# A change to a kernel

A Trainium2 kernel in Tile. Each change is traced through the code before it is run; then its result is given, and at the end why.

## The inputs

From the reference program:

~~~python
D_MODEL = 1024
BATCH = 1
SEQ = 256
DEPTH = 2
CTX_LEN = 256
GRID_W = 64
ATT_HEADS = 8
ATT_KV_HEADS = 2
ATT_GROUP = ATT_HEADS // ATT_KV_HEADS
ATT_HEAD_DIM = 64
WINDOW = 128
ATT_BLOCK = 128
BAND_SIDE = WINDOW // ATT_BLOCK
ROPE_BASE = 10000.0
ML_HEADS = 4
ML_DK = 64
ML_DV = 128
ML_CONV_W = 3
HG_HEADS = 4
HG_DK = 64
HG_DV = 128
CHUNK = 64
D_FF = ((8 * D_MODEL // 3 + 127) // 128) * 128
N_BRANCH = 3
N_SUB = 3
N_MOD = 3 * N_SUB
EPS = 1e-6
ATT_Q = ATT_HEADS * ATT_HEAD_DIM
ATT_KV = ATT_KV_HEADS * ATT_HEAD_DIM
ML_QK = ML_HEADS * ML_DK
ML_V = ML_HEADS * ML_DV
HG_K = HG_HEADS * HG_DK
HG_V = HG_HEADS * HG_DV
COLUMN_SIZES = (ATT_Q, ATT_KV, ATT_KV,
                ML_QK, ML_QK, ML_V, ML_V, 2 * ML_HEADS, 2 * ML_HEADS,
                HG_K, HG_K, HG_K, HG_V, HG_V,
                N_BRANCH * D_MODEL)
D_IN = sum(COLUMN_SIZES)
kernel_name = "hybrid_swa_mlstm_hgrn2_diffusion_block"
_drawn_inputs = setup_inputs
def setup_inputs(seed: int = 0) -> dict:
    key = jax.random.key(seed)
    ks = jax.random.split(key, 24)
    f32 = jnp.float32
    def nrm(k, shape, scale):
        return jax.random.normal(k, shape, f32) * scale
    return {
        "x": nrm(ks[0], (BATCH, SEQ, D_MODEL), 1.0),
        "c": nrm(ks[1], (BATCH, D_MODEL), 1.0),
        "ctx": nrm(ks[2], (BATCH, CTX_LEN, D_MODEL), 1.0),
        "c_ctx": nrm(ks[3], (D_MODEL,), 1.0),
        "w_ada": nrm(ks[4], (DEPTH, D_MODEL, N_MOD * D_MODEL), 0.5 * D_MODEL ** -0.5),
        "b_ada": nrm(ks[5], (DEPTH, N_MOD * D_MODEL), 0.02),
        "norm_pre": 1.0 + nrm(ks[6], (DEPTH, N_SUB, D_MODEL), 0.02),
        "norm_post": 1.0 + nrm(ks[7], (DEPTH, N_SUB, D_MODEL), 0.02),
        "ffn_w1": nrm(ks[8], (DEPTH, 2, D_MODEL, D_FF), D_MODEL ** -0.5),
        "ffn_w3": nrm(ks[9], (DEPTH, 2, D_MODEL, D_FF), D_MODEL ** -0.5),
        "ffn_w2": nrm(ks[10], (DEPTH, 2, D_FF, D_MODEL), D_FF ** -0.5),
        "w_in": nrm(ks[11], (DEPTH, D_MODEL, D_IN), D_MODEL ** -0.5),
        "att_sink": nrm(ks[12], (DEPTH, ATT_HEADS), 0.5),
        "ml_conv": nrm(ks[13], (DEPTH, ML_CONV_W, 2 * ML_QK), ML_CONV_W ** -0.5),
        "ml_f_bias": jnp.linspace(3.0, 6.0, ML_HEADS, dtype=f32) + nrm(ks[14], (DEPTH, 2, ML_HEADS), 0.1),
        "ml_norm": 1.0 + nrm(ks[15], (DEPTH, ML_V), 0.02),
        "hg_lb_logits": nrm(ks[16], (DEPTH, HG_K), 0.1),
        "hg_norm": 1.0 + nrm(ks[17], (DEPTH, HG_V), 0.02),
        "w_branch_att": nrm(ks[18], (DEPTH, ATT_Q, D_MODEL), ATT_Q ** -0.5),
        "w_branch_ml": nrm(ks[19], (DEPTH, ML_V, D_MODEL), ML_V ** -0.5),
        "w_branch_hg": nrm(ks[20], (DEPTH, HG_V, D_MODEL), HG_V ** -0.5),
        "w_out": nrm(ks[21], (DEPTH, D_MODEL, D_MODEL), D_MODEL ** -0.5),
    }
def setup_inputs(seed=0):
    import zlib
    import numpy as np
    out = dict(_drawn_inputs(seed))
    spreads = {}
    factors = {'norm_pre': 3.966,
     'norm_post': 5.436,
     'att_sink': 8.0,
     'ml_norm': 8.0,
     'hg_lb_logits': 8.0,
     'hg_norm': 8.0}
    for name, (base, spread) in spreads.items():
        noise = np.random.default_rng([zlib.crc32(name.encode()), seed]).standard_normal(out[name].shape)
        drawn = base * np.exp(spread * noise) if base else spread * noise
        out[name] = __import__('jax').numpy.asarray(drawn.astype(out[name].dtype))
    for name, factor in factors.items():
        out[name] = (out[name] * factor).astype(out[name].dtype)
    return out
~~~

## The kernel

This version passes the check below. Parts that the changes do not touch are left out, as marked.

~~~python
import numpy as np
import concourse.bacc as bacc
import concourse.bass as bass
import concourse.tile as tile
from concourse import mybir
from concourse.bass_utils import run_bass_kernel_spmd
F32 = mybir.dt.float32
F32R = mybir.dt.float32r
I32 = mybir.dt.int32
U8 = mybir.dt.uint8
AF = mybir.ActivationFunctionType
ALU = mybir.AluOpType
AX = mybir.AxisListType
PSUM = bass.MemoryType.PSUM
D = 1024
KD = 8
LX = 256
LC = 256
T = LC + LX
DFF = 2816
KF = DFF // 128
DEPTH = 2
EPS = 1e-6
GRID_W = 64
ROPE_BASE = 10000.0
OFF_AQ, OFF_AK, OFF_MQ, OFF_MV, OFF_MO = 0, 512, 768, 1280, 1792
OFF_GATE, OFF_HQ, OFF_HF, OFF_HI, OFF_HG, OFF_BR = 2304, 2320, 2576, 3088, 3600, 4112
C_ID, C_SEL, C_M = 0, 128, 130
NCONST = 386
R_MLN, R_HGN, R_CONV = 0, 8, 16
XS = (256, 512, 0)
CS = (0, 256, 1)
NSLAB = 30
NCAR = 17
NRAW, NHI = 3, 4
ACC, BX, MX = 3, 2, 3
FIN = ((11, 1, 10, 1), (4, 0, 8, 0), (4, 0, 12, 1), (0, 0, 0, 0))
MIXB = (8, 4)
def consts():
    cf = np.zeros((128, NCONST), np.float32)
    i = np.arange(128)
    cf[:, C_ID:C_ID + 128] = np.eye(128)
    cf[:, C_M:C_M + 128] = np.where(i[None, :] <= i[:, None], 0.0, -1e30)
    cf[:, C_M + 128:C_M + 256] = np.where(i[None, :] >= i[:, None], 0.0, -1e30)
    for s in range(2):
        cf[:, C_SEL + s] = (i % 32 == s)
    rows = LX // GRID_W
    row = np.repeat(np.arange(rows, dtype=np.float32), GRID_W)
    col = np.tile(np.arange(GRID_W, dtype=np.float32), rows)
    inv = (np.float32(ROPE_BASE) ** (-np.arange(16, dtype=np.float32) / np.float32(16))).astype(np.float32)
    dp = i % 64
    pos = np.where((dp < 32)[:, None], row[None, :], col[None, :]).astype(np.float32)
    ang = (pos * inv[dp % 16][:, None]).astype(np.float32)
    sgn = np.where(dp % 32 < 16, -1.0, 1.0)[:, None]
    cos = np.cos(ang.astype(np.float64)).astype(np.float32)
    sin = (np.sin(ang.astype(np.float64)) * sgn).astype(np.float32)
    rope = np.stack([cos * np.float32(0.125), sin * np.float32(0.125), cos, sin], axis=1).astype(np.float32)
    lv = np.zeros((128, 7, 128), np.float32)
    for n in range(7):
        h = 1 << n
        lv[:, n, :] = (i[:, None] // (2 * h) == i[None, :] // (2 * h)) & (i[:, None] // h != i[None, :] // h)
    return cf, lv, rope
def body(tc, I, out, dbg=None):
    nc = tc.nc
    with tc.tile_pool(name="cst", bufs=1) as cst, \
            tc.tile_pool(name="slab", bufs=NSLAB) as slabp, \
            tc.tile_pool(name="tmp", bufs=4) as tmpp, \
            tc.tile_pool(name="sm", bufs=8) as smp, \
            tc.tile_pool(name="stg", bufs=3) as stg, \
            tc.tile_pool(name="acc", bufs=ACC, space=PSUM) as accp, \
            tc.tile_pool(name="bx", bufs=BX, space=PSUM) as bxp, \
            tc.tile_pool(name="mx", bufs=MX, space=PSUM) as mxp:
        cnt = [0]
        def nm(p):
            cnt[0] += 1
            return f"{p}{cnt[0]}"
        def slab(dt=F32, shape=(128, 2, 512)):
            return slabp.tile(list(shape), dt, name=nm("s"), tag="s")
        def tmp(shape=(128, 512)):
            return tmpp.tile(list(shape), F32, name=nm("t"), tag="t")
        def tmb(shape=(128, 512)):
            return tmpp.tile(list(shape), F32, name=nm("u"), tag="u")
        def small(shape, dt=F32):
            return smp.tile(list(shape), dt, name=nm("m"), tag="m")
        def acc(shape=(128, 512)):
            return accp.tile(list(shape), F32, name=nm("a"), tag="a")
        def bx(shape=(128, 512)):
            return bxp.tile(list(shape), F32, name=nm("b"), tag="b")
        def mx(shape=(128, 512)):
            return mxp.tile(list(shape), F32, name=nm("x"), tag="x")
        def mark(label):
            if dbg is not None:
                dbg.append((label, nc.cur_bb.bb.instructions[-1].name))
        def cap(t, p0, np_, base, dims):
            v = t[p0:p0 + np_]
            return bass.AP(v.tensor, v.offset + base, [list(v.ap[0])] + [list(d) for d in dims])
        mm = nc.tensor.matmul
        V = nc.vector
        S = nc.scalar
        G = nc.gpsimd
        cf = cst.tile([128, C_M], F32, name="cf")
        nc.sync.dma_start(cf, I["cf"][:, 0:C_M])
        idr = cst.tile([128, 128], F32R, name="idr")
        mkr = cst.tile([128, 2, 128], F32R, name="mkr")
        lvm = cst.tile([128, 7, 128], U8, name="lvm")
        ident = cf[:, C_ID:C_ID + 128]
        ones = cst.tile([128, 1], F32, name="ones")
        V.memset(ones, 1.0)
        one1 = ones[:, 0:1]
        XT = cst.tile([128, KD, T], F32, name="XT")
        mods = [cst.tile([128, 72, 2], F32, name=f"mod{l}") for l in range(DEPTH)]
        nsink = cst.tile([128, DEPTH, 8], F32, name="nsink")
        fbias = cst.tile([64, DEPTH], F32, name="fbias")
        sc = cst.tile([128, KD, 32], F32, name="sc")
        lbc = cst.tile([128, 2, 2], F32, name="lbc")
        par = {}
        def rows_to_cols(parts, n, name, dma):
            t = tmp((128, 128))
            for r0, cnt_, src in parts:
                dma(t[r0:r0 + cnt_], src)
            ps = mx((128, n))
            nc.tensor.transpose(ps, t[:n, :], ident[:n, :n])
            c = cst.tile([128, n], F32, name=name)
            V.tensor_copy(c, ps)
            return c
        def setup_cond():
            c = rows_to_cols([(0, 8, I["c"].rearrange("b (k p) -> (b k) p", p=128)),
                              (8, 8, I["c_ctx"].rearrange("(k p) -> k p", p=128))], 16, "cc", nc.sync.dma_start)
            V.memset(sc, 0.0)
            S.activation(sc[:, :, 0:2], c.rearrange("p (s k) -> p k s", s=2), AF.Silu)
            par["b0"] = rows_to_cols([(0, 72, I["b_ada"][0].rearrange("(k p) -> k p", p=128))], 72, "pb0", nc.scalar.dma_start)
            par["pre"] = rows_to_cols([(0, 48, I["norm_pre"].rearrange("l s (k p) -> (l s k) p", p=128))], 48, "ppre",
                                      nc.scalar.dma_start)
        def setup_params():
            q = nc.gpsimd
            dma = q.dma_start
            par["post"] = rows_to_cols([(0, 48, I["norm_post"].rearrange("l s (k p) -> (l s k) p", p=128))], 48, "ppost", dma)
            par["b1"] = rows_to_cols([(0, 72, I["b_ada"][1].rearrange("(k p) -> k p", p=128))], 72, "pb1", dma)
            par["mix"] = rows_to_cols([(0, 8, I["ml_norm"].rearrange("l (k p) -> (l k) p", p=128)),
                                       (8, 8, I["hg_norm"].rearrange("l (k p) -> (l k) p", p=128)),
                                       (16, 24, I["ml_conv"].rearrange("l w (k p) -> (l w k) p", p=128)),
                                       (40, 4, I["hg_lb_logits"].rearrange("l (k p) -> (l k) p", p=128))], 44, "pmix", dma)
            lraw = slab(shape=(128, 7, 128))
            dma(lraw, I["lv"])
            V.tensor_copy(lvm, lraw)
            mraw = tmp((128, 256))
            dma(mraw, I["cf"][:, C_M:NCONST])
            V.tensor_copy(idr, ident)
            V.tensor_copy(mkr, mraw.rearrange("p (a b) -> p a b", a=2))
            for l in range(DEPTH):
                dma(nsink[:, l, :], I["att_sink"][l:l + 1, :].to_broadcast([128, 8]))
            V.tensor_scalar(nsink, nsink, -1.0, None, op0=ALU.mult)
            V.memset(fbias, 0.0)
            for l in range(DEPTH):
                for d in range(2):
                    dma(fbias[32 * d:32 * d + 4, l:l + 1], I["ml_f_bias"][l, d].rearrange("(h o) -> h o", o=1))
            lg = par["mix"][:, 40:44]
            a, b = lg[:, 0:2], lg[:, 2:4]
            m, ea, eb = small((128, 2)), small((128, 2)), small((128, 2))
            V.tensor_tensor(m, a, b, op=ALU.max)
            V.tensor_tensor(ea, a, m, op=ALU.subtract)
            V.tensor_tensor(eb, b, m, op=ALU.subtract)
            S.activation(ea, ea, AF.Exp)
            S.activation(eb, eb, AF.Exp)
            V.tensor_tensor(m, ea, eb, op=ALU.add)
            V.reciprocal(m, m)
            V.tensor_tensor(ea, ea, m, op=ALU.mult)
            V.tensor_tensor(eb, eb, m, op=ALU.mult)
            V.tensor_tensor(eb, ea, eb, op=ALU.add)
            V.tensor_tensor(lbc[:, 0, :], eb, ea, op=ALU.subtract)
            V.tensor_scalar(lbc[:, 1, :], lbc[:, 0, :], -1.0, 1.0, op0=ALU.mult, op1=ALU.add)
        def load_tokens():
            src = [I["ctx"][0, 0:128], I["ctx"][0, 128:256], I["x"][0, 0:128], I["x"][0, 128:256]]
            tiles = []
            for a in src:
                t = slab(shape=(128, 1024))
                nc.sync.dma_start(t, a)
                tiles.append(t)
            for d in range(KD):
                ps = acc()
                for b in range(4):
                    nc.tensor.transpose(ps[:, 128 * b:128 * b + 128], tiles[b][:, 128 * d:128 * d + 128], ident)
                if d % 2:
                    V.tensor_copy(XT[:, d, :], ps)
                else:
                    S.copy(XT[:, d, :], ps)
        def raw_load(src, nk, t=None):
            if t is None:
                t = stg.tile([128, 4, 256], F32, name=nm("raw"), tag="raw", bufs=NRAW)
            nc.sync.dma_start(t[:, :nk], src.rearrange("(k p) c -> p k c", p=128))
            return t
        def unit(src, nk, hold=False, eng=None):
            res = []
            for b in range(0, nk, 4):
                n = min(4, nk - b)
                raw = raw_load(src[128 * b:128 * (b + n)], n)
                if hold:
                    hi, lo = slab(F32R, (128, 4, 256)), slab(F32R, (128, 4, 256))
                else:
                    hi = stg.tile([128, 4, 256], F32R, name=nm("wh"), tag="wh", bufs=NHI)
                    lo = stg.tile([128, 4, 256], F32R, name=nm("wl"), tag="wl", bufs=NHI)
                S.copy(hi[:, :n], raw[:, :n])
                (eng or V).tensor_tensor(lo[:, :n], raw[:, :n], hi[:, :n].bitcast(F32), op=ALU.subtract)
                res += [(hi[:, i], lo[:, i]) for i in range(n)]
            return res
        def mm3(ps, w, c0, h, a, b, first, last):
            n = len(w)
            for i in range(n):
                hi, lo = w[i]
                hi, lo = hi[:, c0:c0 + 128], lo[:, c0:c0 + 128]
                mm(ps, hi, h[i][:, 0, a:b], start=first and i == 0, stop=False)
                mm(ps, hi, h[i][:, 1, a:b], start=False, stop=False)
                mm(ps, lo, h[i][:, 0, a:b], start=False, stop=last and i == n - 1)
        def mod_load(l, u, own):
            return [raw_load(I["w_ada"][l, 512 * i:512 * i + 512, 256 * u:256 * u + 256], 4,
                             slab(shape=(128, 4, 256)) if own else None) for i in range(2)]
        def mod_unit(l, u, own=False):
            raw = mod_load(l, u, own)
            with tc.high_priority():
                mod_mm(l, u, raw, V.tensor_copy)
        def mod_mm(l, u, raw, copy):
            if True:
                bank = mx()
                ps = bank[:, 0:256]
                for k in range(KD):
                    j = 32 * (k % 4)
                    mm(ps[j:j + 32, :], sc[:, k, :], raw[k // 4][:, k % 4, :], start=k < 4, stop=k >= 4, tile_position=(0, j))
                sb = tmp((128, 256))
                copy(sb, ps)
                p2 = bank[:, 256:260].rearrange("p (i s) -> p i s", i=2)
                for i in range(2):
                    mm(p2[:, i, :], sb[:, 128 * i:128 * i + 128], cf[:, C_SEL:C_SEL + 2], start=True, stop=True)
                V.tensor_tensor(mods[l][:, 2 * u:2 * u + 2, :], p2, par[f"b{l}"][:, 2 * u:2 * u + 2, None].to_broadcast([128, 2, 2]),
                                op=ALU.add)
        def gvec(name, r0, n):
            return par[name][:, r0:r0 + n, None].to_broadcast([128, n, 2])
        def pre_cols(l, j, d0, n):
            A = small((128, n, 2))
            V.scalar_tensor_tensor(A, mods[l][:, 24 * j + 8 + d0:24 * j + 8 + d0 + n, :], 1.0, gvec("pre", 8 * (3 * l + j) + d0, n),
                                   op0=ALU.add, op1=ALU.mult)
            return A
        def post_cols(l, j, w):
            g = small((128, 8, 2))
            V.scalar_tensor_tensor(g, mods[l][:, 24 * j + 16:24 * j + 24, :], w, gvec("post", 8 * (3 * l + j), 8),
                                   op0=ALU.mult, op1=ALU.mult)
            return g
        def rsqrt_cols(ps, n, scale):
            t, i1, y, b = small((128, n)), small((128, n), I32), small((128, n)), small((128, n))
            V.tensor_scalar(t, ps, scale, EPS, op0=ALU.mult, op1=ALU.add)
            V.tensor_scalar(i1, t.bitcast(I32), 1, None, op0=ALU.logical_shift_right)
            V.tensor_scalar(y.bitcast(I32), i1, -1.0, float(0x5F3759DF), op0=ALU.mult, op1=ALU.add)
            V.tensor_scalar(t, t, -0.5, None, op0=ALU.mult)
            for _ in range(3):
                V.tensor_tensor(b, y, y, op=ALU.mult)
                V.tensor_tensor(b, b, t, op=ALU.mult)
                V.scalar_tensor_tensor(y, b, 1.5, y, op0=ALU.add, op1=ALU.mult)
            return y
        def row_bcast(y, j0, nb, ps):
            for b in range(nb):
                mm(ps[:, 128 * b:128 * b + 128], y[:, j0 + b:j0 + b + 1].to_broadcast([128, 128]), ident, start=True, stop=True)
        def col_sums(ps, j0, sq, nb, first, last):
            for b in range(nb):
                mm(ps[:, j0 + b:j0 + b + 1], sq[:, 128 * b:128 * b + 128], one1, start=first and b == 0, stop=last and b == nb - 1)
        class Pre:
            def __init__(self, l, j):
                self.l, self.j = l, j
                self.h = [None] * KD
                self.A = None
            def chunk(self, d, A, st, r):
                lo, hi, s = st
                if self.h[d] is None:
                    self.h[d] = slab(F32R)
                h, B = self.h[d], mods[self.l][:, 24 * self.j + d, s:s + 1]
                u = tmp((128, 256))
                V.scalar_tensor_tensor(u, XT[:, d, lo:hi], A[:, s:s + 1], r, op0=ALU.mult, op1=ALU.mult)
                S.activation(h[:, 0, lo:hi], u, AF.Identity, bias=B, scale=1.0)
                V.scalar_tensor_tensor(h[:, 1, lo:hi], u, B, h[:, 0, lo:hi].bitcast(F32), op0=ALU.add, op1=ALU.subtract)
            def run(self, st, r):
                if self.A is None:
                    self.A = pre_cols(self.l, self.j, 0, KD)
                for d in range(KD):
                    self.chunk(d, self.A[:, d, :], st, r)
        def square_sum(dst, a, b, eng):
            S.activation(dst[:, a:b], XT[:, 0, a:b], AF.Square)
            for d in range(1, KD):
                q = tmp()
                S.activation(q[:, a:b], XT[:, d, a:b], AF.Square)
                eng.tensor_tensor(dst[:, a:b], dst[:, a:b], q[:, a:b], op=ALU.add)
        class Post:
            def __init__(self, l, j, w, streams):
                self.mk = (l, j, w)
                self.streams = streams
                self.cs = {}
            def begin(self, y, st):
                self.y = y
                self.aY, self.aG, self.aX, self.SX = st
                a, b = self.streams[0][0], self.streams[-1][1]
                square_sum(self.SX, a, b, G)
                R = smp.tile([128, KD, 2, 3], F32, name=nm("R"), tag="R", bufs=2)
                g = post_cols(*self.mk)
                V.memset(R[:, :, :, 0:1], 1.0)
                V.tensor_copy(R[:, :, :, 2], g)
                V.tensor_tensor(R[:, :, :, 1], g, g, op=ALU.mult)
                self.R = R
            def chunk(self, d, ps, sts):
                R = self.R
                y = self.y(d)
                a, b = sts[0][0], sts[-1][1]
                for lo, hi, s in sts:
                    S.activation(y[:, lo:hi], ps[:, lo:hi], AF.Copy, scale=R[:, d, s, 2:3])
                if d < 6:
                    qy, qg, qx = (self.aY, self.aG, self.aX) if d == 0 else (tmb(), tmp(), tmb())
                    S.activation(qy[:, a:b], ps[:, a:b], AF.Square)
                    for lo, hi, s in sts:
                        S.activation(qg[:, lo:hi], ps[:, lo:hi], AF.Square, scale=R[:, d, s, 2:3])
                    V.tensor_tensor(qx[:, a:b], XT[:, d, a:b], y[:, a:b], op=ALU.mult)
                    if d:
                        for acc_, q, e in ((self.aY, qy, V), (self.aG, qg, G), (self.aX, qx, G)):
                            e.tensor_tensor(acc_[:, a:b], acc_[:, a:b], q[:, a:b], op=ALU.add)
                    return
                for lo, hi, s in sts:
                    qy, qx = tmp((128, 256)), tmb((128, 256))
                    S.activation(qy, ps[:, lo:hi], AF.Square)
                    V.tensor_tensor(qx, ps[:, lo:hi], XT[:, d, lo:hi], op=ALU.mult)
                    if d == 6:
                        cs = self.cs[s] = mx((128, 2, 4))
                        for i, q in ((3, self.SX), (0, self.aY), (1, self.aG), (2, self.aX)):
                            for t in range(2):
                                mm(cs[:, t, i:i + 1], q[:, lo + 128 * t:lo + 128 * t + 128], one1, start=i == 3 and t == 0, stop=False)
                    cs = self.cs[s]
                    for t in range(2):
                        tk = slice(128 * t, 128 * t + 128)
                        mm(cs[:, t, 0:2], qy[:, tk], R[:, d, s, 0:2], start=False, stop=False)
                        mm(cs[:, t, 2:3], qx[:, tk], R[:, d, s, 2:3], start=False, stop=d == 7 and t == 1)
            def finish(self, st, pre):
                lo, hi, s = st
                t = small((128, 2, 4))
                V.tensor_scalar(t, self.cs[s], 1.0 / D, None, op0=ALU.mult)
                y1 = rsqrt_cols(t[:, :, 0], 2, 1.0)
                r = mx((128, 256))
                row_bcast(y1, 0, 2, r)
                if pre is not None:
                    m = small((128, 2))
                    V.tensor_tensor(m, t[:, :, 1], y1, op=ALU.mult)
                    V.scalar_tensor_tensor(m, t[:, :, 2], 2.0, m, op0=ALU.mult, op1=ALU.add)
                    V.tensor_tensor(m, m, y1, op=ALU.mult)
                    V.tensor_tensor(m, m, t[:, :, 3], op=ALU.add)
                    V.tensor_scalar(m, m, 0.0, None, op0=ALU.max)
                    y2 = rsqrt_cols(m, 2, 1.0)
                    r2 = mx((128, 256))
                    row_bcast(y2, 0, 2, r2)
                for d in range(KD):
                    yt = self.y(d)[:, lo:hi]
                    xt = XT[:, d, lo:hi]
                    V.tensor_tensor(yt, yt, r, op=ALU.mult)
                    G.tensor_tensor(xt, xt, yt, op=ALU.add)
                    if pre is not None:
                        if pre.A is None:
                            pre.A = pre_cols(pre.l, pre.j, 0, KD)
                        pre.chunk(d, pre.A[:, d, :], st, r2)
        fillers = []
        ahead = []
        def fill(n=1):
            for _ in range(n):
                if fillers:
                    mod_unit(*fillers.pop(0))
        def preload(n):
            for _ in range(n):
                if fillers:
                    m = fillers.pop(0)
                    ahead.append((*m, mod_load(*m, True)))
        def flush(n):
            for _ in range(n):
                if ahead:
                    mod_mm(*ahead.pop(0), S.copy)
        def passes(accs, h, sts):
            n = len(ahead)
            for i, (lo, hi, _) in enumerate(sts):
                flush(-(-n // len(sts)))
                grp = accs[:ACC]
                for i in range(KD):
                    for ps, w, c0 in grp:
                        mm3(ps[:, lo:hi], w[i:i + 1], c0, h[i:i + 1], lo, hi, i == 0, i == KD - 1)
                for ps, w, c0 in accs[ACC:]:
                    mm3(ps[:, lo:hi], w, c0, h, lo, hi, True, True)
        def ffn(l, f, h, post, streams, pre):
# ... lines 387 to 389 left out
            def gate(p1, p3):
                t = tmb()
                S.activation(t[:, a:b], p1[:, a:b], AF.Silu)
                V.tensor_tensor(t[:, a:b], t[:, a:b], p3[:, a:b], op=ALU.mult)
                gt = slab(F32R)
                S.copy(gt[:, 0, a:b], t[:, a:b])
                V.tensor_tensor(gt[:, 1, a:b], t[:, a:b], gt[:, 0, a:b].bitcast(F32), op=ALU.subtract)
                g.append(gt)
# ... lines 398 to 419 left out
            def ysl(d):
                if d // 2 not in ys:
                    ys[d // 2] = slab()
                return ys[d // 2][:, d % 2]
            for dg in range(4):
# ... lines 425 to 440 left out
                if dg < 3:
                    fill(FIN[2 * l + f][1])
            preload(FIN[2 * l + f][2])
        def proj(Win, col0, n, h, a, b, cb):
            for u in range(n):
                w = unit(Win[:, col0 + 256 * u:col0 + 256 * u + 256], KD)
                for c in range(2):
                    ps = acc()
                    mm3(ps[:, a:b], w, 128 * c, h, a, b, True, True)
                    cb(2 * u + c, ps)
        def proj_tok(Win, col0, h, dst):
            for u in range(2):
                w = unit(Win[:, col0 + 256 * u:col0 + 256 * u + 256], KD)
                for t in range(4):
                    ps = acc((128, 256))
                    tk = slice(128 * t, 128 * t + 128)
                    for k in range(KD):
                        hi, lo = w[k]
                        mm(ps, h[k][:, 0, tk], hi, start=k == 0, stop=False)
                        mm(ps, h[k][:, 0, tk], lo, start=False, stop=False)
                        mm(ps, h[k][:, 1, tk], hi, start=False, stop=k == KD - 1)
                    S.copy(dst[t // 2][:, t % 2, 256 * u:256 * u + 256], ps)
        def split_to(dst, src):
            S.copy(dst[0], src)
            V.tensor_tensor(dst[1], src, dst[0].bitcast(F32), op=ALU.subtract)
# ... lines 466 to 479 left out
            def __init__(self, n):
                self.t = [slab() for _ in range(n)]
                self.f4 = list(range(n))
                self.f2 = []
            def lowest(self):
                self.low = min(getattr(self, 'low', 99), len(self.f4))
            def a4(self):
                i = self.f4.pop(0)
                self.lowest()
                return (self.t[i], i, None)
            def a2(self):
                if not self.f2:
                    i = self.f4.pop(0)
                    self.f2 += [(i, 0), (i, 1)]
                i, k = self.f2.pop(0)
                return (self.t[i][:, k], i, k)
            def free(self, *hs):
                for _, i, k in hs:
                    if k is None:
                        self.f4.append(i)
                    elif (i, 1 - k) in self.f2:
                        self.f2.remove((i, 1 - k))
                        self.f4.append(i)
                    else:
                        self.f2.append((i, k))
        def r32(t):
            return t.bitcast(F32R)
        def mix(l, h, post, need_c, pre):
# ... lines 508 to 512 left out
            C = Carriers(NCAR)
            FBh, KSh, QPh, HVh = ([C.a4(), C.a4()] for _ in range(4))
            Fb, KS, QP, HV = ([t[0] for t in x] for x in (FBh, KSh, QPh, HVh))
            def cb_hf(i, ps):
                d, ci = i // 2, i % 2
                f, k = Fb[ci][:, 1 - d, :], KS[ci][:, d, :]
                S.activation(f, ps, AF.Sigmoid)
                S.activation(k, ps, AF.Sigmoid, scale=-1.0)
                if l > 0:
                    lb, om = lbc[:, 0, ci:ci + 1], lbc[:, 1, ci:ci + 1]
                    V.tensor_scalar(f, f, om, lb, op0=ALU.mult, op1=ALU.add)
                    V.tensor_scalar(k, k, om, None, op0=ALU.mult)
# ... lines 525 to 530 left out
            def cb_hq(i, ps):
                t, q = tmb(), hqs[i][0]
                S.activation(t[:, a:b], ps[:, a:b], AF.Sigmoid)
                V.scalar_tensor_tensor(q[:, a:b], ps[:, a:b], 0.125, t[:, a:b], op0=ALU.mult, op1=ALU.mult)
                for d in range(2):
                    V.tensor_tensor(QP[i][:, d, a:b], q[:, a:b], Fb[i][:, d, a:b], op=ALU.mult)
# ... lines 537 to 540 left out
            def hgrn(ci):
# ... lines 542 to 544 left out
                A, ACX = [Ah[0][0], Ah[1][0]], Ah[2][0]
                kch = [C.a2(), C.a2()]
                tot = Fb[ci]
                def level(kt, qap, n):
                    for e in range(2):
                        ps = (bx if e else mx)((128, 4, 128))
                        for bk in range(2 * st0, 4):
                            mm(ps[:, bk, :], kt[64 * e:64 * e + 64, 128 * bk:128 * bk + 128], qap(e, bk), start=True, stop=True)
                        src = ps.rearrange("p (s k) c -> p s k c", s=2)[:, st0:2]
                        dst = cap(A[e], 0, 128, 512 * st0, [[512, nst], [384, 2], [1, 128]])
                        if n is None:
                            S.copy(dst, src)
                        else:
                            V.copy_predicated(dst, lvm[:, n, None, None, :].to_broadcast([128, nst, 2, 128]), src)
# ... lines 559 to 561 left out
                for n in range(9):
# ... lines 563 to 587 left out
                    if n < 8:
# ... lines 589 to 598 left out
                        t2 = smp.tile([128, 2, nb // 2], F32, name=nm("tot"), tag=f"tot{n}", bufs=2 if n > 2 else 1) if n else tmp((128, 2, 256))
# ... lines 600 to 602 left out
                O = []
# ... lines 604 to 618 left out
            MQ, MK = MQh[0], MKh[0]
            for ci in range(2):
                mark(f"hgrn{l}")
                O = hgrn(ci)
# ... lines 623 to 645 left out
            MV = [t[0] for t in MVh]
# ... lines 647 to 676 left out
            def scans(dst, src, op1):
                V.tensor_tensor_scan(dst[0:32], o32, src[0:32], 0.0, ALU.mult, op1)
                V.tensor_tensor_scan(dst[32:64, 255::-1], o32b, src[32:64, 255::-1], 0.0, ALU.mult, op1)
                V.tensor_tensor_scan(dst[32:64, 511:255:-1], o32b, src[32:64, 511:255:-1], dst[32:64, 0:1], ALU.mult, op1)
# ... lines 681 to 692 left out
            mcol = smp.tile([128, 2, 4, 2, 4], F32, name=nm("mcol"), tag="mcol", bufs=1)
# ... lines 694 to 699 left out
            RNG = {2: ((0, 384), (0, 512)), 3: ((0, 512), (128, 512)), 0: ((0, 128), (0, 256)), 1: ((0, 256), (128, 256))}
            DIAG = {2: 0, 3: 384, 0: 0, 1: 128}
            POS = (2, 0, 1, 3)
            BKS = (2, 3) + ((0, 1) if need_c else ())
# ... lines 704 to 734 left out
                        if r1 > r0:
                            S.activation(Dt[bk][:, d, r0:r1], ps[:, o + r0:o + r1], AF.Exp, bias=bias)
                for bk in BKS:
                    ps = mx()
                    qb = q[:, 128 * bk:128 * bk + 128]
                    if bk >= 2:
                        mm(ps[:, 0:128], qb, k[:, 256:384], start=True, stop=True)
                        mm(ps[:, 128:384], qb, k[:, 0:256], start=True, stop=True)
                        mm(ps[:, 384:512], qb, k[:, 384:512], start=True, stop=True)
                    else:
                        mm(ps[:, 0:256], qb, k[:, 0:256], start=True, stop=True)
                    for d in range(2):
                        r0, r1 = RNG[bk][d]
                        dd = Dt[bk][:, d, r0:r1]
                        V.tensor_tensor_reduce(dd, ps[:, r0:r1], dd, 1.0, 0.0, ALU.mult, ALU.add, den[:, bk, d:d + 1])
                b0 = 2 * st0
                dn, rr = den[:, b0:4, :], small((128, 4, 2))
                V.scalar_tensor_tensor(rr[:, b0:4], dn, -1.0, dn, op0=ALU.mult, op1=ALU.max)
                V.tensor_tensor(rr[:, b0:4], rr[:, b0:4], mcol[:, 1, b0:4, :, hd], op=ALU.max)
                V.reciprocal(rr[:, b0:4], rr[:, b0:4])
                PTxh = C.a4()
                PTx = PTxh[0].rearrange("p a (b c) -> p (a b) c", b=2)
                PTch = C.a2() if need_c else None
                PTc = PTch[0].rearrange("p (b c) -> p b c", b=2) if need_c else None
                for bk in BKS:
                    full = 1 if bk in (2, 0) else 0
                    w = 512 if bk >= 2 else 256
                    part = 1 - full
                    r0, r1 = RNG[bk][part]
                    Pm = Dt[bk][:, full, 0:w]
                    V.tensor_scalar(Pm, Pm, rr[:, bk, full:full + 1], None, op0=ALU.mult)
                    V.scalar_tensor_tensor(Dt[bk][:, full, r0:r1], Dt[bk][:, part, r0:r1], rr[:, bk, part:part + 1],
                                           Dt[bk][:, full, r0:r1], op0=ALU.mult, op1=ALU.add)
                    ns = w // 128
                    pt = mx((128, ns, 128))
                    for s in range(ns):
                        nc.tensor.transpose(pt[:, s, :], Pm[:, 128 * s:128 * s + 128], ident)
                    dst = PTx if bk >= 2 else PTc
                    S.copy(dst[:, :, 128 * (bk % 2):128 * (bk % 2) + 128], pt)
                o = mx()
                dv = slice(128 * hd, 128 * hd + 128)
                if need_c:
                    for s in range(2):
                        mm(o[:, 0:256], MV[0][:, s, dv], PTc[:, s, :], start=s == 0, stop=s == 1)
                for s in range(4):
                    tb = POS[s]
                    mm(o[:, 256:512], MV[tb // 2][:, tb % 2, dv], PTx[:, s, :], start=s == 0, stop=s == 3)
                C.free(*hnd.values(), PTxh)
                if need_c:
                    C.free(PTch)
                return o
            for hd in range(4):
                mark(f"mlstm{l}")
                O = mlstm(hd)
                readout([O], [hd], R_MLN + 4 * l, res_ml, a, b)
            C.free(MQh, MKh, *MVh)
            Y = [t[0] for t in Yh]
            yh = [None] * 8
            def gate_branch(n, bi, off, silu, res, resh, wb):
                rs = [None] * 4
                def put(i, v):
                    rs[i] = slab(F32R)
                    split_to((rs[i][:, 0, a:b], rs[i][:, 1, a:b]), v)
                if off is None:
                    for i in range(4):
                        put(i, res[i][:, a:b])
                else:
                    def cb_gate(i, ps):
                        t = tmb()
                        S.activation(t[:, a:b], ps[:, a:b], AF.Sigmoid)
                        if silu:
                            V.tensor_tensor(t[:, a:b], t[:, a:b], ps[:, a:b], op=ALU.mult)
                        V.tensor_tensor(t[:, a:b], t[:, a:b], res[i][:, a:b], op=ALU.mult)
                        put(i, t[:, a:b])
                    proj(Win, off, 2, h, a, b, cb_gate)
                for dg in range(4):
                    sg = [tmb(), tmb()]
                    def cb_br(i, ps):
                        S.activation(sg[i][:, a:b], ps[:, a:b], AF.Sigmoid)
                    proj(Win, OFF_BR + 1024 * bi + 256 * dg, 1, h, a, b, cb_br)
                    w = unit(I[wb][l][:, 256 * dg:256 * dg + 256], 4)
                    for c in range(2):
                        ps = acc()
                        mm3(ps[:, a:b], w, 128 * c, rs, a, b, True, True)
                        yc, sc_ = Y[dg][:, c, a:b], sg[c][:, a:b]
                        if n == 0:
                            V.tensor_tensor(yc, sc_, ps[:, a:b], op=ALU.mult)
                        else:
                            V.tensor_tensor(sc_, sc_, ps[:, a:b], op=ALU.mult)
                            G.tensor_tensor(yc, yc, sc_, op=ALU.add)
                        if n == 2:
                            t = slab(F32R)
                            split_to((t[:, 0, a:b], t[:, 1, a:b]), yc)
                            yh[2 * dg + c] = t
                C.free(*resh)
            mark(f"GBhg{l}")
            gate_branch(0, 2, OFF_HG, True, res_hg, resh, "w_branch_hg")
            mark(f"atproj{l}")
            AQh, AKh, AVh, rth = [C.a4(), C.a4()], C.a4(), C.a2(), C.a4()
            AQ, AKK = [t[0] for t in AQh], AKh[0]
            AV = AVh[0].rearrange("p (b c) -> p b c", b=4)
            rtab = rth[0].rearrange("p a (b c) -> p (a b) c", b=2)
            nc.sync.dma_start(rtab, I["rope"])
            def rope(dst, ps, lo, n):
                x, t = tmb((128, 256)), tmb((128, 256))
                cs_, sn_ = rtab[:, 2 * n, :], rtab[:, 2 * n + 1, :]
                S.copy(x, ps[:, 256:512])
                V.stream_shuffle(t, x, [(i + 16) % 32 for i in range(32)])
                V.tensor_tensor(x, x, cs_, op=ALU.mult)
                V.tensor_tensor(t, t, sn_, op=ALU.mult)
                V.tensor_tensor(dst[:, 256:512], x, t, op=ALU.add)
                if lo == 0:
                    S.activation(dst[:, 0:256], ps[:, 0:256], AF.Copy, scale=0.125 if n == 0 else 1.0)
            proj(Win, OFF_AQ, 2, h, a, b, lambda i, ps: rope(AQ[i // 2][:, i % 2, :], ps, a, 0))
            def cb_kv(i, ps):
                if i == 0:
                    rope(AKK[:, 0, :], ps, 0, 1)
                    sw = mx()
                    mm(sw[0:64, :], ident[:, 64:128], AKK[:, 0, :], start=True, stop=True)
                    mm(sw[64:128, :], ident[:, 0:64], AKK[:, 0, :], start=True, stop=True, tile_position=(0, 64))
                    S.copy(AKK[:, 1, :], sw)
                else:
                    v = tmb()
                    S.copy(v, ps)
                    pt = mx((128, 4, 128))
                    for t in range(4):
                        nc.tensor.transpose(pt[:, t, :], v[:, 128 * t:128 * t + 128], ident)
                    S.copy(AV, pt)
            proj(Win, OFF_AK, 1, h, 0, 512, cb_kv)
            C.free(rth)
            resa = [C.a4(), C.a4()]
            res_at = [resa[i // 2][0][:, i % 2] for i in range(4)]
            def attention(j):
                o = mx()
                for e in range(2):
                    hd = 2 * j + e
                    g = hd // 4
                    p0 = slice(64 * e, 64 * e + 64)
                    q = AQ[j // 2][p0, j % 2, :]
                    k = AKK[p0, 0 if g == e else 1, :]
                    ns = nsink[:, l, hd:hd + 1]
                    m, rs, se = small((128, 4)), small((128, 4)), small((128, 4))
                    ps = {}
                    for bk in (2, 3):
                        p = bx()
                        mm(p, q[:, 128 * bk:128 * bk + 128], k, start=True, stop=False)
                        c0 = 384 if bk == 2 else 256
                        mm(p[:, c0:c0 + 128], idr, mkr[:, bk - 2, :], start=False, stop=True)
                        V.reduce_max(m[:, bk:bk + 1], p, axis=AX.X)
                        ps[bk] = p
                    if need_c:
                        p = mx((128, 2, 256))
                        for bk in range(2):
                            mm(p[:, bk, :], q[:, 128 * bk:128 * bk + 128], k[:, 0:256], start=True, stop=True)
                        V.reduce_max(m[:, 0:2], p, axis=AX.X)
                        ps[0], ps[1] = p[:, 0, :], p[:, 1, :]
                    b0 = 2 * st0
                    V.tensor_scalar(m[:, b0:], m[:, b0:], -1.0, ns, op0=ALU.mult, op1=ALU.min)
                    V.tensor_scalar(se[:, b0:], m[:, b0:], ns, None, op0=ALU.subtract)
                    S.activation(se[:, b0:], se[:, b0:], AF.Exp)
                    ph = [C.a4()] + ([C.a2()] if need_c else [])
                    pr = {}
                    for bk in range(b0, 4):
                        t = ph[0][0][:, bk - 2, :] if bk >= 2 else ph[1][0][:, 256 * bk:256 * bk + 256]
                        S.activation(t, ps[bk], AF.Exp, bias=m[:, bk:bk + 1], accum_out=rs[:, bk:bk + 1])
                        pr[bk] = t
                    V.tensor_tensor(rs[:, b0:], rs[:, b0:], se[:, b0:], op=ALU.add)
                    V.reciprocal(rs[:, b0:], rs[:, b0:])
                    pth = [C.a4()] + ([C.a2()] if need_c else [])
                    PTx = pth[0][0].rearrange("p a (b c) -> p (a b) c", b=2)
                    PTc = pth[1][0].rearrange("p (b c) -> p b c", b=2) if need_c else None
                    for bk in range(b0, 4):
                        t = pr[bk]
                        V.tensor_scalar(t, t, rs[:, bk:bk + 1], None, op0=ALU.mult)
                        n = 4 if bk >= 2 else 2
                        pt = mx((128, n, 128))
                        for s in range(n):
                            nc.tensor.transpose(pt[:, s, :], t[:, 128 * s:128 * s + 128], ident)
                        S.copy((PTx if bk >= 2 else PTc)[:, :, 128 * (bk % 2):128 * (bk % 2) + 128], pt)
                    gc = slice(64 * g, 64 * g + 64)
                    tp = (0, 64 * e)
                    if need_c:
                        for s in range(2):
                            mm(o[p0, 0:256], AV[:, s, gc], PTc[:, s, :], start=s == 0, stop=s == 1, tile_position=tp)
                    for s in range(4):
                        mm(o[p0, 256:512], AV[:, s, gc], PTx[:, s, :], start=s == 0, stop=s == 3, tile_position=tp)
                    C.free(*ph, *pth)
                S.copy(res_at[j][:, a:b], o[:, a:b])
            mark(f"att{l}")
            for j in range(4):
                attention(j)
            C.free(*AQh, AKh, AVh)
            mark(f"GBml{l}")
            gate_branch(1, 1, OFF_MO, False, res_ml, resm, "w_branch_ml")
            mark(f"GBat{l}")
            gate_branch(2, 0, None, False, res_at, resa, "w_branch_att")
            mark(f"wout{l}")
            sth = [C.a4(), C.a4()]
            post.begin(lambda d: Y[d // 2][:, d % 2], [sth[i // 2][0][:, i % 2] for i in range(4)])
            ws = []
            for dg in range(4):
                ws.append(unit(I["w_out"][l][:, 256 * dg:256 * dg + 256], KD, dg > 0 and need_c))
                if dg == 0 or not need_c:
                    for c in range(2):
                        ps = acc()
                        mm3(ps[:, a:b], ws[dg], 128 * c, yh, a, b, True, True)
                        post.chunk(2 * dg + c, ps, streams)
            for st in streams:
                if need_c:
                    for dg in range(1, 4):
                        for c in range(2):
                            ps = acc()
                            mm3(ps[:, st[0]:st[1]], ws[dg], 128 * c, yh, st[0], st[1], True, True)
                            post.chunk(2 * dg + c, ps, [st])
                post.finish(st, pre)
            preload(MIXB[l])
        mark("setup")
        setup_cond()
        load_tokens()
        both = [CS, XS]
        pre = Pre(0, 0)
        sx = tmb()
        square_sum(sx, 0, 512, V)
        cs0 = mx((128, 4))
        col_sums(cs0, 0, sx, 4, True, True)
        y0 = rsqrt_cols(cs0, 4, 1.0 / D)
        rr0 = mx()
        row_bcast(y0, 0, 4, rr0)
        mark("mod0")
        for u in range(4):
            mod_unit(0, u, True)
            mod_unit(0, 4 + u, True)
            A = pre_cols(0, 0, 2 * u, 2)
            for i in range(2):
                for st in both:
                    pre.chunk(2 * u + i, A[:, i, :], st, rr0[:, st[0]:st[1]])
        setup_params()
        fillers += [(0, u) for u in range(8, 36)]
        fillers += [(1, u) for u in range(36)]
        for l in range(DEPTH):
            last = l == DEPTH - 1
            sts = [XS] if last else both
            mark(f"F0_{l}")
            pm = Pre(l, 1)
            ffn(l, 0, pre.h, Post(l, 0, 0.5, both), both, pm)
            mark(f"hgproj{l}")
            pf = Pre(l, 2)
            mix(l, pm.h, Post(l, 1, 1.0, sts), not last, pf)
            mark(f"F1_{l}")
            pre = Pre(l + 1, 0) if not last else None
            ffn(l, 1, pf.h, Post(l, 2, 0.5, sts), sts, pre)
        for t in range(2):
            o = slab(shape=(128, 1024))
            for g in range(2):
                ps = mx()
                for d in range(4):
                    nc.tensor.transpose(ps[:, 128 * d:128 * d + 128], XT[:, 4 * g + d, 256 + 128 * t:384 + 128 * t], ident)
                V.tensor_copy(o[:, 512 * g:512 * g + 512], ps)
            nc.sync.dma_start(out[0, 128 * t:128 * t + 128], o)
def kernel(**inputs):
    arrays = {k: np.asarray(v) for k, v in inputs.items()}
    arrays["cf"], arrays["lv"], arrays["rope"] = consts()
    nc = bacc.Bacc("TRN2", target_bir_lowering=False, num_devices=1)
    io = {k: nc.dram_tensor(f"in_{k}_dram", v.shape, mybir.dt.from_np(v.dtype), kind="ExternalInput").ap() for k, v in arrays.items()}
    out = nc.dram_tensor("out_0_dram", (1, LX, D), F32, kind="ExternalOutput").ap()
    with tile.TileContext(nc) as tc:
        body(tc, io, out)
    r = run_bass_kernel_spmd(nc, [{f"in_{k}_dram": v for k, v in arrays.items()}], core_ids=[0])
    return np.asarray(r.results[0]["out_0_dram"]).reshape(1, LX, D)
~~~

## The check

Each version is built for the chip and then run in the instruction-level simulator with its race detector on. The run must end, and the outputs must be finite and agree with the reference within bounds. A version can fail by a data race, a semaphore race, a deadlock, NaN or inf, wrong values, a read of memory that it has not written, or a refusal by the build. The simulator fills memory that was never written with NaN and refuses most reads of bytes that still belong to an earlier tile. Tile gives a tile its slot at its first write; tiles of one tag take their slots in the order in which the code first writes them, while other ready work may be reordered; a deadlock over slots is found when the kernel is built.

## Change 1, to the kernel above

~~~diff
--- before.py
+++ after.py
@@ -35,7 +35,7 @@
 NRAW, NHI = 3, 4
 ACC, BX, MX = 3, 2, 3
 FIN = ((11, 1, 10, 1), (4, 0, 8, 0), (4, 0, 12, 1), (0, 0, 0, 0))
-MIXB = (8, 4)
+MIXB = ((4, 4), (4, 0))
 def consts():
     cf = np.zeros((128, NCONST), np.float32)
     i = np.arange(128)
@@ -932,6 +932,7 @@
             sth = [C.a4(), C.a4()]
             post.begin(lambda d: Y[d // 2][:, d % 2], [sth[i // 2][0][:, i % 2] for i in range(4)])
             ws = []
+            preload(MIXB[l][0])
             for dg in range(4):
                 ws.append(unit(I["w_out"][l][:, 256 * dg:256 * dg + 256], KD, dg > 0 and need_c))
                 if dg == 0 or not need_c:
@@ -947,7 +948,7 @@
                             mm3(ps[:, st[0]:st[1]], ws[dg], 128 * c, yh, st[0], st[1], True, True)
                             post.chunk(2 * dg + c, ps, [st])
                 post.finish(st, pre)
-            preload(MIXB[l])
+            preload(MIXB[l][1])
         mark("setup")
         setup_cond()
         load_tokens()
~~~

### Trace

1. The diff, in order.
 - Hunk 1 turns `MIXB` from two integers into two pairs, (4, 4) and (4, 0).
 - Hunk 2 adds `preload(MIXB[l][0])` after `post.begin` and before the `dg` loop. It touches `fillers`, `ahead`, slab tag "s" and the sync DMA queue.
 - Hunk 3 makes the closing call `preload(MIXB[l][1])`: 4 units at layer 0 and none at layer 1.

2. Types and names. `preload(n)` uses `range(n)`, and both indexed values are integers. The only printed uses of `MIXB` are the two edited ones. Layer 0 still pops 8 fillers in the same order, and layer 1 still pops up to 4. `mod_load(*m, True)` writes each new slab by DMA from `w_ada`, and `mod_mm` later reads the same tiles through `ahead`. No unwritten read comes from the move.

3. Size of the new hold. `mod_load(..., own=True)` makes two slabs of shape (128, 4, 256). That is 4096 bytes per partition, the slot size of tag "s". Four units hold 8 slots, provided four fillers remain. The list starts with 28 + 36 = 64 entries. Layer 0's first ffn has constants 11, 1, 10, 1, and `pre_cols(0, 2, ...)` needs layer-0 units only through 31. The exact use in ffn is partly left out, but layer 1's 36 units have no printed reason to be gone, and the old code popped 8 here. Four are taken.

4. When do these 8 slots come back? The readers are the matmuls in `mod_mm`, reached through `flush` inside `passes`, in the ffn after mix. Their `mx()` banks come after the `mx` tiles of both `post.finish` calls, so tag order keeps those matmuls from running before `finish`. The 8 slots stay held through all of w_out.

5. Other slabs live at w_out in layer 0, where `need_c` is true.
 - `Y` covers four carriers, written by `post.chunk` through `self.y(d)` and read in `finish`: 4.
 - `sth` is two carriers holding aY, aG, aX and SX, read by the column sums at d == 6 of each stream: 2.
 - `yh` has eight separate F32R slabs, read by every w_out product, XS included: 8.
 - The other 11 carriers, `h` and the gate `rs` slabs have had their last reads, so they can release.
 The sum is 14, and 22 with the new preload. `NSLAB` is 30, which leaves 8.

6. Demand of the `dg` loop. dg 0 uses the "wh"/"wl" staging tags. For dg 1, 2 and 3, `unit(..., KD, dg > 0 and need_c)` runs with `hold` true. KD = 8 gives two batches of one hi and one lo slab, so 4 slabs per dg and 12 in all. dg 1 brings the total to 26 and dg 2 to 30. dg 3 asks for slots 31 to 34.

7. Does the passing code fit? It has 14 + 12 = 26 at this point. `finish(CS)` then asks for 8 `pre.h` slabs, making 34. h[0] to h[3] fit. After the CS products, the XS products for d = 2 and 3 can go into `acc` banks without waiting for `finish(CS)`. Their completion ends `ws[1]` and returns 4 slots, giving 22 + 8 = 30. The old version therefore fits exactly, with the 16 preload slabs requested only after both finishes.

8. Question: can the new version get slots for `ws[3]` by the same escape? `ws[1]` and `ws[2]` are last read by the XS products in `mm3(ps[:, st[0]:st[1]], ws[dg], ...)` on the second trip of `for st in streams`. Those products write new `acc()` tiles. The CS trip comes first and takes six acc tiles, d = 2 to 7. The CS tiles for d = 6 and 7 are first written by products with `ws[3]`, which has no slot. Tiles of one tag are first written in code order, so the XS acc tile for d = 2 cannot be written before them.

9. The remaining holders: `yh` waits for the XS products. `sth` waits for the XS column sums at d == 6. `Y` waits for `finish`. The preloaded weights wait for `passes`, behind `finish`. Each needs the CS d = 6 product, which needs `ws[3]`, which needs one of their slots. Three `acc` banks do not help, because the obstacle is tag order and not bank count. The cycle is closed.

10. Layer 1 has `need_c` false, so `hold` is false and w_out adds no slabs. The new preload of at most 8 beside 14 live ones fits. The fault is confined to layer 0.

11. Forecast: the layer-0 preload makes a slab demand of 34 against 30, with no releaser able to run before the request. This is a slot deadlock, certain on every schedule and found when the kernel is built. No earlier race or wrong value appears in the moved lines.

Verdict before the run: it deadlocks (chance of passing: 4 in 100).

### Result

The version deadlocked.

~~~text
DeadlockException: Deadlock detected!
Tile R2116_13550 (needed by I-13553, InstMemset from kernel.py::301) is waiting for a slot of tag 'R' of pool 'sm' (bufs=2); all of that tag's slots are held by R1258_7948, R1661_10538.
Tile s1292_8076 (needed by I-8078, InstTensorCopy from kernel.py::202) is waiting for a slot of tag 's' of pool 'slab' (bufs=30); all of that tag's slots are held by s1197_7581, s1199_7599, s1214_7689, s1216_7707, s1231_7797, s1233_7815, s1248_7905, s1250_7923, s1260_7954, s1261_7956, s1262_7958, s1263_7960, s1264_7962, s1265_7964, s1266_7966, s1267_7968, s1280_8052, s1281_8053, s1283_8058, s1284_8059, s1286_8064, s1287_8065, s1289_8070, s1290_8071, s587_3583, s588_3584, s589_3585, s590_3586, s592_3588, s601_3597.
Tile raw1437_9084 (needed by I-9085, InstDMACopy from kernel.py::190) is waiting for a slot of tag 'raw' of pool 'stg' (bufs=3); all of that tag's slots are held by raw1291_8074, raw1294_8080, raw1436_9082.
If the tiles on a line above must be live at the same time, raise bufs= for their tag or give some of them another tag.
  line 1001, in kernel: with tile.TileContext(nc) as tc:
~~~

## Trying a fix

Steps 6, 8 and 9 found it. The 30 holders are s1260 to s1267 (preload), s1280 to s1290 (`ws[1]`, `ws[2]`), eight `yh` slabs and six carriers; s1292 is the first of `ws[3]`. At layer 0 the preload must be requested behind `ws[3]` and `pre.h`.

~~~diff
--- before.py
+++ after.py
@@ -933,5 +933,6 @@
             post.begin(lambda d: Y[d // 2][:, d % 2], [sth[i // 2][0][:, i % 2] for i in range(4)])
             ws = []
-            preload(MIXB[l][0])
+            if not need_c:
+                preload(MIXB[l][0])
             for dg in range(4):
                 ws.append(unit(I["w_out"][l][:, 256 * dg:256 * dg + 256], KD, dg > 0 and need_c))
@@ -943,4 +944,6 @@
             for st in streams:
                 if need_c:
+                    if st is XS:
+                        preload(MIXB[l][0])
                     for dg in range(1, 4):
                         for c in range(2):
~~~

At layer 0 the four units now follow `finish(CS)` in tag order. The passing peak of 14 + 12 + 4, then `ws[1]` returned for `h[4]` to `h[7]`, is unchanged. XS products and `finish(XS)` request no slabs, so `ws[2]` and `ws[3]` can return eight slots for the preload. Layer 1 needs 14 + 8, then eight for `pre.h`, which is 30. The left-out ffn lines are the remaining risk, though they receive the same units in `ahead`. Chance of passing: 90 in 100.

The patched version passed the check.

The run confirms that the move clears the deadlock, `R` and `raw` waits included, and that layer 1's early `preload`, of at most four units, builds; it tests neither hunk alone, and the patched version was not run on a chip. The patch cures the fault. It gives up layer 0's preload ahead of the CS trip, keeping four units ahead of the XS trip. That count rests on `streams` in `mix`, whose binding is left out: `st is XS` holds there only if the list carries that same tuple. The forecast's doubt about the left-out ffn lines was a guess.

## Why change 1 failed

The rule that decides the case is stated with the check: tiles of one tag are first written in the order of the code. In `acc` it keeps the XS products, which would release held weights, behind CS products that need the missing slab. Before the change the only `preload` of w_out stood after both `finish` calls, so its slabs were requested last, when no w_out product was still waiting for a slot.

On a chip. The build stops while the instructions are being ordered, so no program exists and nothing reaches a chip.

The trace in hindsight. Steps 5 to 9 decided it, and the message's split of the 30 holders bears out their counts.

Step 10 has one false phrase: "w_out adds no slabs". `finish(XS)` writes 8 `pre.h` slabs at layer 1. The total is at most 14 + 8 + 8 = 30 even if nothing releases, and `yh` has had its last read by then, so its conclusion holds. The patched version keeps the early `preload` at layer 1 and passes, which bears it out.

Step 3 took the remaining fillers with ffn partly left out; the 8 preload holders confirm four units. Step 7's exact fit at 30 also holds in the patched version, which requests the early units behind `pre.h`.

To carry over. When a prefetch into a shared tag moves ahead of a section that holds slots of that tag, add its slots to that section's peak. Then check whether any holder's last reader can run before the blocked request, given the first-write order of the reader's own output tag.
